# A change to a kernel

A Trainium2 kernel in raw Bass. Each change is traced through the code before it is run; then its result is given, and at the end why.

## The inputs

From the reference program:

~~~python
D_MODEL = 1024
BATCH = 1
SEQ = 256
DEPTH = 2
N_MIXERS = 2
N_GLA_LAYERS = (DEPTH + 1) // 2
N_DIFF_LAYERS = DEPTH // 2
RMS_EPS = 1e-6
GLA_HEADS = 4
GLA_DK = D_MODEL // 2 // GLA_HEADS
GLA_DV = D_MODEL // GLA_HEADS
GLA_GATE_RANK = 16
GLA_TAU = 16.0
GLA_CHUNK = 64
GLA_QK = GLA_HEADS * GLA_DK
GLA_V = GLA_HEADS * GLA_DV
GLA_IN = 2 * GLA_QK + 2 * GLA_V + GLA_GATE_RANK
DIFF_HEADS = D_MODEL // 128
DIFF_DH = 64
DIFF_DV = 2 * DIFF_DH
DIFF_QK = 2 * DIFF_HEADS * DIFF_DH
DIFF_VW = DIFF_HEADS * DIFF_DV
DIFF_IN = 2 * DIFF_QK + DIFF_VW
ROPE_DIMS = DIFF_DH // 4
ROPE_THETA = 500000.0
Q_BLOCK = 128
PEER_HEADS = 8
PEER_NKEYS = 128
PEER_N_EXPERTS = PEER_NKEYS * PEER_NKEYS
PEER_DKEY = 128
PEER_TOPK = 16
PEER_TOKEN_BLOCK = 128
kernel_name = "hybrid_gla_diffattn_peer"
_drawn_inputs = setup_inputs
def setup_inputs(seed: int = 0) -> dict:
    key = jax.random.key(seed)
    ks = jax.random.split(key, 24)
    f32 = jnp.float32
    D = D_MODEL
    def nrm(k, shape, scale):
        return jax.random.normal(k, shape, f32) * scale
    x = jax.random.normal(ks[0], (BATCH, SEQ, D), f32)
    positions = jnp.broadcast_to(jnp.arange(SEQ, dtype=jnp.int32)[None, :], (BATCH, SEQ))
    return {
        "x": x,
        "positions": positions,
        "norm_mix": 1.0 + nrm(ks[1], (DEPTH, D), 0.02),
        "norm_ffn": 1.0 + nrm(ks[2], (DEPTH, D), 0.02),
        "norm_final": 1.0 + nrm(ks[3], (D,), 0.02),
        "gla_w_in": nrm(ks[4], (N_GLA_LAYERS, D, GLA_IN), D ** -0.5),
        "gla_w_gate_up": nrm(ks[5], (N_GLA_LAYERS, GLA_GATE_RANK, GLA_QK), GLA_GATE_RANK ** -0.5),
        "gla_b_gate": nrm(ks[6], (N_GLA_LAYERS, GLA_QK), 0.1),
        "gla_norm": 1.0 + nrm(ks[7], (N_GLA_LAYERS, GLA_HEADS, GLA_DV), 0.02),
        "gla_w_out": nrm(ks[8], (N_GLA_LAYERS, GLA_V, D), GLA_V ** -0.5),
        "diff_w_in": nrm(ks[9], (N_DIFF_LAYERS, D, DIFF_IN), D ** -0.5),
        "diff_lambda_q1": nrm(ks[10], (N_DIFF_LAYERS, DIFF_DH), 0.1),
        "diff_lambda_k1": nrm(ks[11], (N_DIFF_LAYERS, DIFF_DH), 0.1),
        "diff_lambda_q2": nrm(ks[12], (N_DIFF_LAYERS, DIFF_DH), 0.1),
        "diff_lambda_k2": nrm(ks[13], (N_DIFF_LAYERS, DIFF_DH), 0.1),
        "diff_norm": 1.0 + nrm(ks[14], (N_DIFF_LAYERS, DIFF_HEADS, DIFF_DV), 0.02),
        "diff_w_out": nrm(ks[15], (N_DIFF_LAYERS, DIFF_VW, D), DIFF_VW ** -0.5),
        "peer_w_query": nrm(ks[16], (DEPTH, D, PEER_HEADS * 2 * PEER_DKEY), D ** -0.5),
        "peer_sub_keys": nrm(ks[17], (DEPTH, PEER_HEADS, 2, PEER_NKEYS, PEER_DKEY), PEER_DKEY ** -0.5),
        "peer_u": nrm(ks[18], (DEPTH, PEER_N_EXPERTS, D), D ** -0.5),
        "peer_v": nrm(ks[19], (DEPTH, PEER_N_EXPERTS, D), PEER_HEADS ** -0.5),
    }
def setup_inputs(seed=0):
    import zlib
    import numpy as np
    out = dict(_drawn_inputs(seed))
    spreads = {}
    factors = {'norm_final': 3.006, 'diff_lambda_q1': 6.422, 'diff_norm': 3.406}
    for name, (base, spread) in spreads.items():
        noise = np.random.default_rng([zlib.crc32(name.encode()), seed]).standard_normal(out[name].shape)
        drawn = base * np.exp(spread * noise) if base else spread * noise
        out[name] = __import__('jax').numpy.asarray(drawn.astype(out[name].dtype))
    for name, factor in factors.items():
        out[name] = (out[name] * factor).astype(out[name].dtype)
    return out
~~~

## The kernel

This version passes the check below. Parts that the changes do not touch are left out, as marked.

~~~python
import math
from contextlib import ExitStack
import numpy as np
import concourse.bass as bass
from concourse import mybir
P = 128
D = 1024
KD = D // P
SEQ = 256
NT = SEQ // P
EPS = 1e-6
NEG = -3.0e38
# ... lines 13 to 15 left out
DH, DDH, DDV = 8, 64, 128
ROPE, THETA = 16, 500000.0
PH, NK, TOPK = 8, 128, 16
HP = 2 * PH
SLOTS = PH * TOPK
PICKS = NT * SLOTS
NEXP = NK * NK
DIAGS = 8
LIST = 2 * TOPK
LISTS = SLOTS // LIST
TILES = 2 * NT
ROWS = TILES * SLOTS
FILL_NS = 1000
START = (0, 128, 256, 384)
BASE = (134, 262)
FINAL = 434
LANDED = 4
# ... lines 33 to 42 stand in the diff
FFN_T = OUT_END[1] + 1
# ... lines 44 to 55 stand in the diff
UNITS = (("q", 0), ("q", 1), ("k", 0), ("k", 1), ("v", 0), ("v", 1), ("r", 0), ("r", 1), ("v", 2), ("out", 0),
         ("out", 1), ("query", 0), ("v", 3), ("scores", 0), ("r", 2), ("r", 3), ("out", 2), ("out", 3), ("query", 1), ("scores", 1), ("query", 2),
# ... lines 58 to 64 stand in the diff
SUM_T = [n + LANDED + SUM_LAG for n in range(ROWS)]
WBLK = KD * 512
A_Q, A_K, A_V, A_R, A_HX, A_KEYT = 24576, 25600, 26624, 28672, 28672, 30720
A_WQ = 8192
A_AT, A_ST, A_KN = (2560, 0), (3072, 512, 1536), 4096
A_QRY, A_SC = 2560, (3072, 3584, 0, 512)
A_HN, A_CAND, A_EQ = 26624, 28672, 29184
A_FIRST = (28928, 29440)
L_GG, L_TS, L_TI, L_TIF, L_BS, L_BP, L_PAF, L_IJ, L_SM, L_END = 0, 256, 320, 384, 448, 480, 512, 576, 640, 644
# ... lines 74 to 86 left out
ROW = 2 * D
# ... lines 88 to 90 left out
def homes():
    home, turn, before, last, used = [], [], [], {}, {}
    for n in range(ROWS):
        if n < len(FIRST):
            at = FIRST[n]
        elif n < SLOTS:
            at = EARLY[(n - len(FIRST)) % len(EARLY)]
        else:
            at = LATE[(n - SLOTS) % len(LATE)]
# ... lines 100 to 106 left out
SUMMED = [n for n in range(ROWS) if n not in ADDED]
# ... lines 108 to 111 left out
def trunk_kernel(nc, x, x_t, gains_t, positions, norm_ffn, norm_final,
# ... lines 113 to 116 left out
    i32, u32 = mybir.dt.int32, mybir.dt.uint32
    ALU, ACT, AX = mybir.AluOpType, mybir.ActivationFunctionType, mybir.AxisListType
    ctx = ExitStack()
    with ctx:
# ... lines 121 to 123 left out
        def S(name):
            if name not in sems:
                sems[name] = ctx.enter_context(nc.semaphore(name))
            return sems[name]
        arena = sb("arena", [P, 32768])
        h = sb("h", [P, NT, D])
        hnT = sb("hnT", [P, NT, KD, P])
        raw = sb("raw", [P, 4, D])
# ... lines 132 to 135 left out
        hrows = sb("hrows", [P, NT, D])
        gains = sb("gains", [P, 60])
        stat = sb("stat", [P, 66])
        gate_up = hrows[0:GRANK, 1, 0:GH * GDK]
        gate_low = hrows[0:GRANK, 1, GH * GDK:GH * GDK + SEQ]
        pos_i = sb("pos_i", [P, NT], i32)
        w_glr = sb("w_glr", [P, KD, GRANK])
        g_e3 = sb("g_e3", [P, D])
        work = sb("work", [P, 8 * D])
# ... lines 145 to 157 left out
        ST_SS, ST_V, ST_Y, ST_T, ST_DEC, ST_Y0 = 0, 8, 16, 24, 32, 64
# ... lines 159 to 163 left out
        def half_block(n, k):
            place = half_at(n)
            if place == "work3":
                return x1(X_KEPT, k * 512, 512) if k < 2 else words[:, D + (k - 2) * 512:D + (k - 1) * 512]
            return ar(place + k * 512, 512)
        def x1(unit, off=0, n=D):
            return work[:, unit * D + off:unit * D + off + n]
# ... lines 171 to 185 left out
        def u_row(n):
            return pair(n)[:, 0:D]
        def v_row(n):
            return pair(n)[:, D:ROW]
# ... lines 190 to 197 left out
        def _(sp):
# ... lines 199 to 208 left out
            sp.dma_start(hrows[:, 1, :], norm_ffn[0].rearrange("(a n) -> a n", a=1).broadcast_to([P, D])
# ... lines 210 to 219 left out
            def load_halves(m, first, w, blocks):
                for j in range(2 * blocks):
                    n = HALVES * m + first + j
                    if n == 0:
                        sp.wait_ge(S("listed"), NT * LISTS)
                    if n % HALVES in KEPT:
                        if m:
                            continue
                        if KEPT[n] in EARLY:
                            sp.wait_ge(S("v_used"), summed_to(max(p for p in range(SLOTS) if HOME[p] == KEPT[n])))
# ... lines 230 to 232 left out
                    if half_at(n) == "work3":
                        for at0, part in ((0, x1(X_KEPT)), (D, words[:, D:2 * D])):
                            sp.dma_start(part, w[j // 2][:, c0 + at0:c0 + at0 + D]
# ... lines 236 to 244 left out
            sp.dma_start(out[0, 0:P, :], ar(A_FINAL, D)).then_inc(S("out_stored"), 16)
            sp.wait_ge(S("out_ready"), 2)
            sp.dma_start(out[0, P:2 * P, 0:512], ar(A_FINAL + D, 512)).then_inc(S("out_stored"), 16)
# ... lines 248 to 250 left out
        def _(pool):
# ... lines 252 to 277 left out
            for n in range(ROWS - APART):
# ... lines 279 to 292 left out
                if n == SLOTS:
# ... lines 294 to 299 left out
                pool.indirect_dma_start(
                    pair(n), None, table,
                    bass.IndirectOffsetOnAxis(ap=places[:, o:o + 1].bitcast(u32), axis=0)
                    ).then_inc(S(f"pair_loaded_{HOME[n]}"), 16)
            half_rows = peer_uv.rearrange("l e (w d) -> (l e w) d", w=2)
            for n in range(ROWS - APART, ROWS):
                pool.wait_ge(S("v_used"), summed_to(BEFORE[n]))
                o = n - (ROWS - APART)
                pool.indirect_dma_start(
                    u_row(n), None, half_rows,
                    bass.IndirectOffsetOnAxis(ap=apart_u[:, o:o + 1].bitcast(u32), axis=0)
                    ).then_inc(S(f"u_loaded{n}"), 16)
            for n in range(ROWS - APART, ROWS):
                o = n - (ROWS - APART)
                pool.indirect_dma_start(
                    v_row(n), None, half_rows,
                    bass.IndirectOffsetOnAxis(ap=apart_v[:, o:o + 1].bitcast(u32), axis=0)
                    ).then_inc(S(f"pair_loaded_{HOME[n]}"), 16)
        @block.tensor
        def _(pe):
# ... lines 320 to 393 left out
            def gla_kv(n):
# ... lines 395 to 402 left out
                for hh in range(GH):
                    o = (2, 0, 0)[n] * BANK + hh * GDV
                    last = nc.tensor.matmul(
                        bank_all[:, o:o + GDV],
                        arena[r0:r0 + GCH, A_KN + (m * GH + hh) * P:A_KN + (m * GH + hh + 1) * P],
                        arena[r0:r0 + GCH, A_V + m * D + hh * GDV:A_V + m * D + (hh + 1) * GDV],
                        start=True, stop=True)
                last.then_inc(S("kv_done"), 1)
            def gla_out(m):
# ... lines 412 to 416 left out
                for hh in range(GH):
                    o = 2 * BANK + hh * GDV
                    nc.tensor.matmul(bank_all[:, o:o + GDV], ar(A_AT[m] + hh * P, P), ar(A_V + m * D + hh * GDV, GDV),
# ... lines 420 to 428 left out
            def o_transposes(m):
# ... lines 430 to 432 left out
                for k in range(KD):
# ... lines 434 to 436 left out
                    last = nc.tensor.transpose(bank_all[:, c:c + P], ar(A_R + m * D + k * P, P), ident[:])
# ... lines 438 to 455 left out
            def query(m, b, beside=None):
# ... lines 457 to 460 left out
                for g in range(4):
                    for k in range(KD):
                        if n in QUERY_T:
                            at(QUERY_T[n] + query_ticks(n) * (KD * g + k + 1) / (4 * KD))
                        last = nc.tensor.matmul(dst[:, g * P:(g + 1) * P], query_block(b)[:, k * 512 + g * P:k * 512 + (g + 1) * P],
                                                ar(A_HN + m * D + k * P, P), start=(k == 0), stop=(k == KD - 1))
# ... lines 467 to 478 left out
            def expert_sum(n):
                tile = n // SLOTS
                if n % SLOTS == 0 and tile >= NT:
# ... lines 482 to 487 left out
                for half in range(2):
                    last = nc.tensor.matmul(bank(2 * (tile % NT) + half),
                                            diags[:, slot * P:(slot + 1) * P],
                                            v_row(n)[:, half * 512:(half + 1) * 512],
                                            start=(n == SUMMED[0] or n % SLOTS == 0), stop=(n % SLOTS == SLOTS - 1))
                    if n == ROWS - 1 and half == 0:
# ... lines 494 to 496 left out
            def at(t):
                nonlocal summed
                while summed < ROWS and SUM_T[summed] < int(t):
                    if summed not in ADDED:
                        expert_sum(summed)
                    summed += 1
# ... lines 503 to 527 left out
            def diff(m, t):
                def scores(n):
                    hh = n % DH
                    if n % DH:
# ... lines 532 to 540 left out
                def attn_transposes(n):
                    pe.wait_ge(S("attn_ready"), n + 1)
                    if n >= 2:
                        pe.wait_ge(S("attnT_ready"), n - 1)
                    for kt in range(m + 1):
                        last = nc.tensor.transpose(bank(2 * m + n % 2)[:, kt * P:(kt + 1) * P],
                                                   x1(X_ATT, n % 2 * 256 + kt * P, P), ident[:])
                    last.then_inc(S("attn_transposed"), 1)
                def outputs(n):
                    hh = n % DH
                    pe.wait_ge(S("attnT_ready"), n + 1)
                    for kt in range(m + 1):
                        last = nc.tensor.matmul(bank_all[:, 4 * BANK + hh * P:4 * BANK + (hh + 1) * P],
                                                x1(X_ATT, 512 + n % 2 * 256 + kt * P, P),
                                                ar(A_DV + kt * D + hh * DDV, DDV),
# ... lines 556 to 570 stand in the diff
                pe.wait_ge(S("mix_rows"), m + 1)
                if m == 0:
                    pe.wait_ge(S("scores_out"), 4 * NT)
                turn(x1(X_HX), 4, "mix_turned")
                at(t + IN_T)
                pe.wait_ge(S("mix_T"), m + 1)
                for b in range(6):
                    if b == 4:
# ... lines 579 to 581 left out
                    if b > 3:
                        pe.wait_ge(S("in1_evicted"), 6 * m + b - 1)
                    block1(t + IN_END[b] - KD * IN_STEP, bank((6, 7, 4, 5, 4, 5)[b]))
                at(t + IN_END[5])
                pe.wait_ge(S("rope_ready"), 2 * m + 2)
                pe.wait_ge(S("q_T"), m + 1)
                turn(x1(X_K), 6, "k_turned")
                at(t + ATT_T)
# ... lines 590 to 595 stand in the diff
                at(t + OUT_T + 1)
                pe.wait_ge(S("o1_T"), m + 1)
                for b in range(2):
                    block1(t + OUT_END[b] - KD * IN_STEP, bank(4 + b))
                gain_rows(G_FFN + KD, 6, "gains_spread")
                at(t + FFN_T + 3)
                pe.wait_ge(S("ffn1_rows"), m + 1)
                turn(hrows[:, m, :], 6, "ffn1_turned")
# ... lines 604 to 682 left out
            at(QUERY_T[2])
# ... lines 684 to 691 left out
            at(QUERY_T[7] + QUERY_TICKS + 2)
# ... lines 693 to 699 left out
        def _(act):
# ... lines 701 to 706 left out
            def root(n, width):
                act.wait_ge(S("mean_ready"), n)
                A(stat[:, ST_T:ST_T + width], stat[:, ST_V:ST_V + width], ACT.Sqrt).then_inc(S("root_ready"), 1)
            def hx_rows():
                act.preload_act_table(ACT.Sqrt)
                act.wait_ge(S("x0_loaded"), 16)
                A(raw[:, 0, :], h[:, 0, :], ACT.Square, accum_out=stat[:, ST_SS:ST_SS + 1]
                  ).then_inc(S("squares_summed"), 1)
                root(1, NT)
# ... lines 716 to 741 left out
            def first_scores_out(half):
                if half == 0:
                    act.wait_ge(S("scale_ready"), 3)
# ... lines 745 to 769 left out
            def squared(m):
                return ar(A_HN + D, D) if m else spare[:, 0:D]
            def o_squares(m):
                act.wait_ge(S("gla_o_done"), m + 1)
                for hh in range(GH):
                    last = A(squared(m)[:, hh * GDV:(hh + 1) * GDV],
                             bank_all[:, 2 * BANK + hh * GDV:2 * BANK + (hh + 1) * GDV], ACT.Square,
                             accum_out=stat[:, ST_SS + hh:ST_SS + hh + 1])
                last.then_inc(S("o_squares"), 1)
            def o_root(m):
                act.preload_act_table(ACT.Sqrt)
                root(2 + 2 * m, GH)
# ... lines 782 to 787 left out
            def squares2(m):
                act.wait_ge(S("out_out"), 2 * m + 2)
                A(squared(m), h[:, m, :], ACT.Square, accum_out=stat[:, ST_SS:ST_SS + 1]
                  ).then_inc(S("squares_summed"), 1)
                root(3 + 2 * m, 1)
# ... lines 793 to 798 left out
            def hn2_turned(half):
                act.wait_ge(S("hn2_transposed"), half + 1)
                A(ar(A_HN + D + half * 512, 512), bank(2 + half), ACT.Copy).then_inc(S("hn2T_ready"), 1)
# ... lines 802 to 829 left out
            def at(t):
                nonlocal ticks, acted, raised
                while ticks < int(t):
                    while raised < TILES * LISTS and needed_at(raised) <= ticks:
                        gate_exps(raised)
                        raised += 1
                    while acted < ROWS and acted + LANDED <= ticks:
                        expert_weight(acted)
                        acted += 1
                    ticks += 1
            def evicted(dst, src, done, scale=1.0):
                A(dst, src, ACT.Copy, scale=scale).then_inc(S(done), 1)
            def gained1(turned, m, b, gain, done):
                act.wait_ge(S(turned), m + 1)
                for k in range(KD):
# ... lines 845 to 854 stand in the diff
                if n >= 2:
                    act.wait_ge(S("attn_ready"), n - 1)
                for half in range(2):
                    last = A(x1(X_P, n % 2 * 512 + half * 256, w), x1(X_S, n % 2 * 512 + half * 256, w), ACT.Exp,
                             bias=stat[:, 52 + (n % 2) * 2 + half:53 + (n % 2) * 2 + half],
                             accum_out=stat[:, 56 + (n % 2) * 2 + half:57 + (n % 2) * 2 + half])
# ... lines 861 to 888 stand in the diff
                    at(t + IN_END[b])
                    act.wait_ge(S("half_used"), 24 * m + 2 * (b + 1))
                    evicted(x1((X_Q, X_K)[b // 2], b % 2 * 512, 512) if b < 4 else ar(A_DV + m * D + b % 2 * 512, 512),
                            bank((6, 7, 4, 5, 4, 5)[b]), "in1_evicted", DDH ** -0.5 if b < 2 else 1.0)
                    if b == 4:
                        act.wait_ge(S("q_turned"), m + 1)
                        evicted(x1(X_QT), bank(6, 2), "q_T")
                act.wait_ge(S("k_turned"), m + 1)
# ... lines 897 to 907 stand in the diff
                for b in range(4):
                    at(t + Q_END[b])
                    act.wait_ge(S("half_used"), 24 * m + 16 + 2 * (b + 1))
                    evicted(x1(X_QRY, b * 512, 512), bank(4 + b), "qry1_evicted")
                    at(t + Q_END[b] + (2 if b < 3 else 1))
                    act.wait_ge(S("scores1_done"), 4 * m + b + 1)
                    evicted(x1(X_SC, b * 512, 512), bank(4 + b), "sc1_evicted")
            def rows_copied():
# ... lines 916 to 960 left out
            at(QUERY_T[1] + query_ticks(1))
            query_out(1)
            scores_out(1)
            at(QUERY_T[2] + query_ticks(2))
# ... lines 965 to 968 left out
            for n in range(3, 4 * NT):
                at(QUERY_T[n] + 4)
                scores_out(n - 1)
                at(QUERY_T[n] + query_ticks(n))
                query_out(n)
            at(QUERY_T[7] + QUERY_TICKS + 2)
            scores_out(4 * NT - 1)
            for m in range(NT):
                layer1(m)
# ... lines 978 to 984 stand in the diff
            act.wait_ge(S("h_updated"), 7)
            A(x1(X_HX, 0, 512), h[:, 1, 0:512], ACT.Square, accum_out=stat[:, ST_SS:ST_SS + 1]
              ).then_inc(S("squares_summed"), 1)
            act.wait_ge(S("h_updated"), 8)
            A(x1(X_HX, 512, 512), h[:, 1, 512:1024], ACT.Square, accum_out=stat[:, ST_SS + 1:ST_SS + 2]
              ).then_inc(S("squares_summed"), 1)
            root(13, 1)
            act.wait_ge(S("last_gained"), 1)
            act.wait_ge(S("scale_ready"), 13)
            A(ar(A_FINAL + D + 512, 512), x1(X_K, 0, 512), ACT.Copy, scale=stat[:, ST_Y:ST_Y + 1]
              ).then_inc(S("last_scaled"), 1)
            act.wait_ge(S("last_scaled"), 1)
            act.dma_start(out[0, P:2 * P, 512:1024], ar(A_FINAL + D + 512, 512)).then_inc(S("last_stored"), 16)
        @block.vector
        def _(dve):
            V = nc.vector
            chain = 0
            def link(ins):
                nonlocal chain
                chain += 1
                ins.then_inc(S("dve_chain"), 1)
                dve.wait_ge(S("dve_chain"), chain)
            def rsqrt(ss, v, y, t, n, width, roots):
                V.tensor_scalar(stat[:, v:v + n], stat[:, ss:ss + n], 1.0 / width, EPS, ALU.mult, ALU.add
                                ).then_inc(S("mean_ready"), 1)
                dve.wait_ge(S("mean_ready"), roots)
                dve.wait_ge(S("root_ready"), roots)
                link(V.reciprocal(stat[:, y:y + n], stat[:, t:t + n]))
                link(V.scalar_tensor_tensor(out=stat[:, t:t + n], in0=stat[:, y:y + n], scalar=-0.5,
                                            in1=stat[:, y:y + n], op0=ALU.mult, op1=ALU.mult))
# ... lines 1015 to 1020 stand in the diff
                dve.wait_ge(S("x1_loaded"), 16)
                link(V.tensor_tensor_reduce(out=raw[:, 1, :], in0=h[:, 1, :], in1=h[:, 1, :], scale=1.0,
                                            scalar=0.0, op0=ALU.mult, op1=ALU.add,
                                            accum_out=stat[:, ST_SS + 1:ST_SS + 2]))
                dve.wait_ge(S("squares_summed"), 1)
                rsqrt(ST_SS, ST_V, ST_Y, ST_T, NT, D, 1)
                dve.wait_ge(S("ident_ready"), 1)
                for m in range(NT):
                    V.tensor_scalar(ar(A_HX + m * P, P), ident[:], stat[:, ST_Y + m:ST_Y + m + 1], None, ALU.mult
# ... lines 1030 to 1040 left out
            def gla_z():
                dve.wait_ge(S("gate_done"), 1)
                for hh in range(GH):
                    last = V.tensor_scalar(g_z[:, hh * SEQ:(hh + 1) * SEQ], bank_all[:, hh * SEQ:(hh + 1) * SEQ],
                                           gains[:, G_BG + hh:G_BG + hh + 1], None, ALU.add)
                last.then_inc(S("z_ready"), 1)
            def gla_ones():
                link(V.memset(g_ones, 1.0))
                link(V.memset(chunked(g_ones)[:, :, 0], 0.0))
            def gla_scan():
                dve.wait_ge(S("z_ready"), 1)
                dve.wait_ge(S("ln_ready"), 1)
                link(V.scalar_tensor_tensor(out=g_z, in0=g_z, scalar=0.0, in1=g_t, op0=ALU.min, op1=ALU.subtract))
                link(V.tensor_tensor_scan(g_cum, g_ones, g_z, 0.0, ALU.mult, ALU.add))
# ... lines 1055 to 1069 left out
            def gla_causal():
                for m in range(NT):
                    link(V.memset(ar(A_AT[m], GH * P), 0.0))
                dve.wait_ge(S("const"), 3)
                for m in range(NT):
                    dve.wait_ge(S("aT_done"), m + 1)
                    for hh in range(GH):
                        last = V.copy_predicated(ar(A_AT[m] + hh * P, P), causalT[:].bitcast(i32),
                                                 bank_all[:, (m * GH + hh) * P:(m * GH + hh + 1) * P])
                    last.then_inc(S("aT_ready"), 1)
            def gla_state(n):
# ... lines 1081 to 1085 left out
                for hh in range(GH):
                    last = V.scalar_tensor_tensor(
                        out=ar(A_ST[n] + hh * GDV, GDV), in0=ar(A_ST[n - 1] + hh * GDV, GDV),
                        scalar=stat[:, ST_DEC + hh * NCH + n:ST_DEC + hh * NCH + n + 1],
                        in1=bank_all[:, hh * GDV:(hh + 1) * GDV], op0=ALU.mult, op1=ALU.add)
                last.then_inc(S("states_ready"), 1)
            def o_rows(m):
                dve.wait_ge(S("o_squares"), m + 1)
                rsqrt(ST_SS, ST_V, ST_Y, ST_T, GH, GDV, 2 + 2 * m)
                for hh in range(GH):
                    o = ar(A_R + m * D + hh * GDV, GDV)
                    if hh % 2 == 0:
                        dve.wait_ge(S("r_out"), 2 * m + hh // 2 + 1)
                    last = V.scalar_tensor_tensor(
                        out=o, in0=bank_all[:, 2 * BANK + hh * GDV:2 * BANK + (hh + 1) * GDV],
                        scalar=stat[:, ST_Y + hh:ST_Y + hh + 1], in1=o, op0=ALU.mult, op1=ALU.mult)
# ... lines 1102 to 1109 left out
            def add_out(m, half):
# ... lines 1111 to 1113 left out
                V.tensor_tensor(hs, hs, bank(unit_bank("out", n)), ALU.add).then_inc(S("out_out"), 1)
            def hn2_rows(m):
                y = ST_Y if m else ST_Y0
                dve.wait_ge(S("squares_summed"), 2 + m)
                rsqrt(ST_SS, ST_V, y, ST_T, 1, D, 3 + 2 * m)
# ... lines 1119 to 1129 left out
            inv = [float(np.float32(THETA) ** np.float32(-i / ROPE)) for i in range(0, ROPE, 2)]
            two_pi = 2 * math.pi
            c1 = 6.28125
            c2 = float(np.float32(np.round((two_pi - c1) * 2 ** 20) / 2 ** 20))
            c3 = float(np.float32(two_pi - c1 - c2))
# ... lines 1135 to 1137 left out
            def angles():
                dve.wait_ge(S("pos_loaded"), 16)
                link(V.tensor_copy(early[:, posf:posf + NT], pos_i[:]))
# ... lines 1141 to 1143 left out
                link(last)
            def reduced(s):
                r, k, a = rt[:, 16 * s:16 * s + 16], early[:, kk + 16 * s:kk + 16 * s + 16], early[:, ang:ang + 16]
                link(V.tensor_scalar(k, a, 1 / two_pi, 0.25 * s, ALU.mult, ALU.add))
                link(V.tensor_scalar(k, k, magic, None, ALU.add))
                link(V.tensor_scalar(k, k, magic, None, ALU.subtract))
                link(V.scalar_tensor_tensor(out=r, in0=k, scalar=-c1, in1=a, op0=ALU.mult, op1=ALU.add))
                link(V.scalar_tensor_tensor(out=r, in0=k, scalar=-c2, in1=r, op0=ALU.mult, op1=ALU.add))
                link(V.scalar_tensor_tensor(out=r, in0=k, scalar=-c3, in1=r, op0=ALU.mult, op1=ALU.add))
                link(V.tensor_scalar(r, r, math.pi / 2 * s, 3.1415925, ALU.add, ALU.min))
                link(V.tensor_scalar(r, r, -3.1415925, None, ALU.max))
                if s:
                    V.memset(rt[:, 32:64], 0.0).then_inc(S("angles_ready"), 1)
            def lam_dots():
                dve.wait_ge(S("lam_loaded"), 64)
                for s in range(2):
                    link(V.tensor_tensor_reduce(out=early[:, 512:576], in0=early[:, 256 + 128 * s:320 + 128 * s],
                                                in1=early[:, 320 + 128 * s:384 + 128 * s], scale=1.0, scalar=0.0,
                                                op0=ALU.mult, op1=ALU.add, accum_out=stat[:, 48 + s:49 + s]))
                V.memset(stat[:, 60:61], 0.0).then_inc(S("lam_dots"), 1)
            def minus_lambda():
                dve.wait_ge(S("lam_exps"), 1)
                link(V.tensor_tensor(stat[:, 61:62], stat[:, 50:51], stat[:, 51:52], ALU.subtract))
                link(V.tensor_scalar(stat[:, 61:62], stat[:, 61:62], lam_init, -1.0, ALU.add, ALU.mult))
            def rope(src, m):
# ... lines 1169 to 1176 left out
                link(V.tensor_tensor(t[3], a, cs(0), ALU.mult))
                V.tensor_tensor(a, t[0], t[1], ALU.subtract)
                V.tensor_tensor(b, t[2], t[3], ALU.add).then_inc(S("rope_ready"), 1)
            def diff(m, t):
                w, first = (m + 1) * P, m * DH
                def mask_and_max(n):
# ... lines 1183 to 1191 left out
                    V.tensor_tensor(s2[:, :, m * P:w], p2[:, :, m * P:w], mask, ALU.add
# ... lines 1193 to 1196 left out
                def combined(n):
                    bf = n % 2
                    dve.wait_ge(S("exp_ready"), n + 1)
                    if n > first:
                        dve.wait_ge(S("attn_ready"), n)
                    link(V.reciprocal(stat[:, 62:64], stat[:, 56 + 2 * bf:58 + 2 * bf]))
                    link(V.tensor_tensor(stat[:, 63:64], stat[:, 63:64], stat[:, 61:62], ALU.mult))
                    second = x1(X_P, bf * 512 + 256, w)
                    link(V.tensor_scalar(second, second, stat[:, 63:64], None, ALU.mult))
                    if n >= 2:
                        dve.wait_ge(S("attn_transposed"), n - 1)
# ... lines 1208 to 1223 stand in the diff
                                           stat[:, ST_Y + hh:ST_Y + hh + 1], 1.0 - lam_init, ALU.mult, ALU.mult)
                last.then_inc(S("o1_rows"), 1)
            def mix_rows(m):
                t = BASE[m]
                at(t + 2 * m)
# ... lines 1229 to 1235 stand in the diff
                at(BASE[m] + IN_END[2 * s + 1] + 1)
                dve.wait_ge(S("in1_evicted"), 6 * m + 2 * s + 2)
                rope((X_Q, X_K)[s], m)
# ... lines 1239 to 1244 stand in the diff
                    hs = h[:, m, b * 512:(b + 1) * 512]
# ... lines 1246 to 1252 stand in the diff
                                       ).then_inc(S("ffn1_rows"), 1)
            steps = 0
            def step(ins):
                nonlocal steps
                steps += 1
                ins.then_inc(S("search_step"), 1)
            def ordered():
                dve.wait_ge(S("search_step"), steps)
            def dot(n):
                if n < ROWS - APART:
                    wait_landed(dve, n)
                else:
# ... lines 1265 to 1271 stand in the diff
                                       scalar=0.0, op0=ALU.mult, op1=ALU.add, accum_out=dots[:, o:o + 1]
                                       ).then_inc(S("u_dotted"), 1)
            def added(n):
                if added_to(n) > 1:
                    dve.wait_ge(S("v_added"), added_to(n) - 1)
                dve.wait_ge(S("weighted"), n + 1)
                o = n % PICKS
                V.scalar_tensor_tensor(out=h[:, 0, :], in0=v_row(n), scalar=weights[:, o:o + 1], in1=h[:, 0, :],
                                       op0=ALU.mult, op1=ALU.add).then_inc(S("v_added"), 1)
            ticks = settled = 0
            def at(t):
                nonlocal ticks, settled
                while ticks < int(t):
                    if 0 <= ticks - LANDED < ROWS:
                        dot(ticks - LANDED)
                    if ticks == ADD_T[0]:
                        add_out(1, 0)
                    if ticks == ADD_T[1]:
                        add_out(1, 1)
                    if ticks == HN2_T:
                        hn2_rows(1)
                    for n in ADDED:
                        if SUM_T[n] == ticks:
                            added(n)
                    while settled < TILES * LISTS and max(needed_at(settled) + GATE_LAG, SETTLE_FIRST) <= ticks:
                        settle(settled)
                        settled += 1
                    ticks += 1
            def tops(off, half):
                return ls(off, 4 * TOPK).rearrange("p (h q k) -> p h q k", h=2, q=2)[:, :, half, :]
            def search(tile, b):
                t = SEARCH[tile * LISTS + b]
                at(t)
                first = tile % NT * SLOTS + b * LIST
# ... lines 1306 to 1311 left out
                def two_rounds(n, ns, src, top, idx):
                    for r in range(2):
                        for kind in range(3 if r == 0 else 2):
                            for j in range(n):
# ... lines 1316 to 1321 left out
                                if j == n - 1:
                                    step(last)
                            used(n * ns)
                            ordered()
                if tile < NT:
                    dve.wait_ge(S("scores_out"), tile * LISTS + b + 1)
                    sc, cand, e = scores_of(b), ar(A_CAND, 2 * 256), ar(A_EQ, 2 * 256)
                else:
                    dve.wait_ge(S("sc1_evicted"), tile * LISTS - 7 + b)
                    sc, cand, e = x1(X_SC, 4 * b * NK, 4 * NK), x1(X_CAND, 0, 2 * 256), x1(X_CAND, 512, 2 * 256)
                ts, ti, tif = L_TS, L_TI, L_TIF
                two_rounds(4, 260, lambda j: sc[:, j * NK:(j + 1) * NK],
                           lambda j, r: ls(ts + j * TOPK + 8 * r, 8),
                           lambda j, r: ls(ti + j * TOPK + 8 * r, 8).bitcast(u32))
                step(V.tensor_copy(ls(tif, 4 * TOPK), ls(ti, 4 * TOPK).bitcast(u32)))
                s1 = tops(L_TS, 0).unsqueeze(3).broadcast_to([P, 2, TOPK, TOPK])
                s2 = tops(L_TS, 1).unsqueeze(2).broadcast_to([P, 2, TOPK, TOPK])
                step(V.tensor_tensor(cand.rearrange("p (h a b) -> p h a b", h=2, a=TOPK), s1, s2, ALU.add))
                used(800)
                ordered()
                bs, bp, gg = L_BS, L_BP, L_GG + first
                two_rounds(2, 410, lambda j: cand[:, j * 256:(j + 1) * 256],
                           lambda j, r: ls(bs + j * TOPK + 8 * r, 8),
                           lambda j, r: ls(bp + j * TOPK + 8 * r, 8).bitcast(u32))
# ... lines 1346 to 1350 left out
                pu = ls(bp, LIST).bitcast(u32)
                V.tensor_scalar(ls(pa, LIST).bitcast(u32), pu, 4, None, ALU.logical_shift_right)
                step(V.tensor_scalar(ls(pa + LIST, LIST).bitcast(u32), pu, 15, None, ALU.bitwise_and))
                used(600)
                ordered()
                step(V.tensor_copy(ls(paf, 2 * LIST), ls(pa, 2 * LIST).bitcast(u32)))
                e3 = e.rearrange("p (s k) -> p s k", k=TOPK)
                e4 = e.rearrange("p (h s k) -> p h s k", h=2, s=TOPK)
                for half in range(2):
                    ordered()
                    step(V.tensor_tensor(e3, ls(paf + half * LIST, LIST).unsqueeze(2).broadcast_to([P, LIST, TOPK]),
# ... lines 1362 to 1364 left out
                    step(V.tensor_tensor(e4, e4, tops(L_TIF, half).unsqueeze(2).broadcast_to([P, 2, TOPK, TOPK]),
# ... lines 1366 to 1368 left out
                    step(V.tensor_reduce(ls(ij + half * LIST, LIST), e3, AX.X, ALU.add))
                    used(600)
                ordered()
                step(V.tensor_scalar(ls(ij, LIST), ls(ij, LIST), float(NK), float(tile // NT * NEXP), ALU.mult, ALU.add))
                ordered()
                if first + LIST == PICKS and tile == TILES - 1:
                    step(V.tensor_tensor(twice, ls(ij + LIST - APART, APART), ls(ij + 2 * LIST - APART, APART), ALU.add))
                    ordered()
                    step(V.tensor_scalar(apart_u.bitcast(i32), twice, 2.0, 0.0, ALU.mult, ALU.add))
                    step(V.tensor_scalar(apart_v.bitcast(i32), twice, 2.0, 1.0, ALU.mult, ALU.add))
                    ordered()
                V.tensor_tensor(places[:, first:first + LIST].bitcast(i32), ls(ij, LIST), ls(ij + LIST, LIST),
                                ALU.add).then_inc(S("listed"), 1)
            def first_search(j):
# ... lines 1383 to 1385 left out
                def two_rounds(row, src, top, idx):
                    for r in range(2):
                        for kind in range(3 if r == 0 else 2):
                            for i in row:
                                t8, i8 = ls(top + i * TOPK + 8 * r, 8), ls(idx + i * TOPK + 8 * r, 8).bitcast(u32)
# ... lines 1391 to 1396 left out
                            step(last)
# ... lines 1398 to 1400 left out
                step(V.tensor_copy(ls(tif, 2 * TOPK), ls(L_TI + 2 * j * TOPK, 2 * TOPK).bitcast(u32)))
                step(V.tensor_tensor(cand.rearrange("p (a b) -> p a b", a=TOPK),
                                     ls(ts, TOPK).unsqueeze(2).broadcast_to([P, TOPK, TOPK]),
                                     ls(ts + TOPK, TOPK).unsqueeze(1).broadcast_to([P, TOPK, TOPK]), ALU.add))
# ... lines 1405 to 1411 left out
                pu = ls(bp, TOPK).bitcast(u32)
                V.tensor_scalar(ls(L_PA, TOPK).bitcast(u32), pu, 4, None, ALU.logical_shift_right)
                step(V.tensor_scalar(ls(L_PA + TOPK, TOPK).bitcast(u32), pu, 15, None, ALU.bitwise_and))
                ordered()
                step(V.tensor_copy(ls(L_PAF, 2 * TOPK), ls(L_PA, 2 * TOPK).bitcast(u32)))
# ... lines 1417 to 1419 left out
                step(V.tensor_tensor(e3, ls(L_PAF, 2 * TOPK).unsqueeze(2).broadcast_to([P, 2 * TOPK, TOPK]),
                                     iota[:].unsqueeze(1).broadcast_to([P, 2 * TOPK, TOPK]), ALU.is_equal))
                ordered()
                step(V.tensor_tensor(e4, e4, ls(tif, 2 * TOPK).rearrange("p (q k) -> p q k", q=2).unsqueeze(2)
                                     .broadcast_to([P, 2, TOPK, TOPK]), ALU.mult))
                ordered()
                step(V.tensor_reduce(ls(L_IJ, 2 * TOPK), e3, AX.X, ALU.add))
                ordered()
                step(V.tensor_scalar(ls(L_IJ, TOPK), ls(L_IJ, TOPK), float(NK), 0.0, ALU.mult, ALU.add))
                ordered()
                V.tensor_tensor(places[:, c:c + TOPK].bitcast(i32), ls(L_IJ, TOPK), ls(L_IJ + TOPK, TOPK),
                                ALU.add).then_inc(S(("first_listed", "listed")[j]), 1)
            def settle(n):
# ... lines 1433 to 1435 left out
                step(V.tensor_reduce(ls(sm, 2), g3, AX.X, ALU.add))
                ordered()
                step(V.reciprocal(ls(sm + 2, 2), ls(sm, 2)))
# ... lines 1439 to 1441 left out
            def add_experts(tile):
                m = tile % NT
                dve.wait_ge(S("v_used"), summed_to((tile + 1) * SLOTS - 1))
                if tile == 0 and ADDED:
                    dve.wait_ge(S("v_added"), len(ADDED))
                for half in range(2):
                    hs = h[:, m, half * 512:(half + 1) * 512]
                    V.tensor_tensor(hs, hs, bank(2 * m + half), ALU.add).then_inc(S("h_updated"), 1)
            def final(m):
                add_experts(NT + m)
                dve.wait_ge(S("squares_summed"), 8 + m)
                rsqrt(ST_SS, ST_V, ST_Y, ST_T, 1, D, 12 + m)
                dve.wait_ge(S("gains_spread"), NT + 1)
                V.scalar_tensor_tensor(out=ar(A_FINAL + m * D, D), in0=h[:, m, :], scalar=stat[:, ST_Y:ST_Y + 1],
                                       in1=bank(4, 2), op0=ALU.mult, op1=ALU.mult).then_inc(S("out_ready"), 1)
            def final_rows():
                dve.wait_ge(S("half_summed"), 1)
                V.tensor_tensor(h[:, 1, 0:512], h[:, 1, 0:512], bank(2), ALU.add).then_inc(S("h_updated"), 1)
                dve.wait_ge(S("v_used"), summed_to(ROWS - 1))
                V.tensor_tensor(h[:, 1, 512:1024], h[:, 1, 512:1024], bank(3), ALU.add).then_inc(S("h_updated"), 1)
# ... lines 1462 to 1466 left out
                link(V.tensor_tensor(stat[:, ST_SS:ST_SS + 1], stat[:, ST_SS:ST_SS + 1], stat[:, ST_SS + 1:ST_SS + 2], ALU.add))
                rsqrt(ST_SS, ST_V, ST_Y, ST_T, 1, D, 13)
                V.scalar_tensor_tensor(out=ar(A_FINAL + D, 512), in0=h[:, 1, 0:512],
                                       scalar=stat[:, ST_Y:ST_Y + 1], in1=bank(4),
# ... lines 1471 to 1517 left out
            for b in range(LISTS):
# ... lines 1519 to 1527 left out
_OUTS = [((1, SEQ, D), "float32")]
# ... lines 1529 to 1559 left out
~~~

## The check

Each version is built for the chip and then run in the instruction-level simulator with its race detector on. The run must end, and the outputs must be finite and agree with the reference within bounds. A version can fail by a data race, a semaphore race, a deadlock, NaN or inf, wrong values, a read of memory that it has not written, or a refusal by the build. The simulator fills memory that was never written with NaN and refuses most reads of bytes that still belong to an earlier tile.

## Change 1, to the kernel above

~~~diff
--- before.py
+++ after.py
@@ -33,10 +33,12 @@
 APART = 2
 AHEAD = 7
 TICKS = ROWS + LANDED + 4
+COPIED = ROWS - SLOTS + 8
 IN_T, IN_STEP, TURN = 5, 0.65, 1.5
 HEAD = 3
 IN_END = [IN_T + KD * IN_STEP * (b + 1) + (TURN if b > 3 else 0) for b in range(6)]
 ATT_T = IN_END[5] + TURN
+LAG = (1, 2)
 NORM_O = ATT_T + (DH + 1) * HEAD + 1
 OUT_T = NORM_O + 3
 OUT_END = [OUT_T + 1 + KD * IN_STEP * (b + 1) for b in range(2)]
@@ -44,12 +46,13 @@
 Q_T, Q_STEP = FFN_T + 4.5, 0.3
 Q_END = [Q_T + 4 * KD * Q_STEP * (b + 1) for b in range(4)]
 SEARCH_T, PAIR_T = Q_END[0] + 3, 16
-SEARCH = [0, 17, 34, 52, 66, 84, 100, 112] + [t + SEARCH_T + PAIR_T * b for t in BASE for b in range(LISTS)]
+SEARCH = [0, 17, 39, 54, 70, 86, 101, 113] + [t + SEARCH_T + PAIR_T * b for t in BASE for b in range(LISTS)]
+SEARCH[12:] = [t + HEAD for t in SEARCH[12:]]
 SEARCH[10], SEARCH[11] = BASE[1] + 2, BASE[1] + IN_END[1] + 2
 GATE_LAG, SETTLE_FIRST = 4, 5
 FIVE_T = 13
 ADD_T, HN2_T = (8, 13), 15
-QUERY_T, QUERY_TICKS = {1: 11, 2: 20, 3: 28, 4: 42, 5: 57, 6: 74, 7: 90}, 14
+QUERY_T, QUERY_TICKS = {1: 13, 2: 20, 3: 34, 4: 49, 5: 64, 6: 80, 7: 96}, 14
 TURN2_T = 24
 EARLY_T = 6
 O_BANK = (6, 2)
@@ -58,7 +61,7 @@
          ("query", 3), ("scores", 2), ("query", 4), ("scores", 3), ("query", 5), ("scores", 4),
          ("query", 6), ("scores", 5), ("query", 7), ("scores", 6), ("scores", 7))
 def query_ticks(n):
-    return 4 if n <= 2 else QUERY_TICKS
+    return 4 if n == 1 else QUERY_TICKS
 def needed_at(n):
     return START[n // LISTS] + n % LISTS * LIST
 SUM_LAG = 2
@@ -556,15 +559,16 @@
                                                 start=(kt == 0), stop=(kt == m))
                     last.then_inc(S("diff_o_done"), 1)
                 first = m * DH
-                for k in range(DH + 2):
+                lag = LAG[m]
+                for k in range(DH + lag + 1):
                     at(t + HEAD * k)
                     if k < DH:
                         scores(first + k)
-                    if k >= 2:
-                        outputs(first + k - 2)
+                    if k > lag:
+                        outputs(first + k - lag - 1)
                     at(t + HEAD * k + 1)
-                    if 1 <= k <= DH:
-                        attn_transposes(first + k - 1)
+                    if 0 <= k - lag < DH:
+                        attn_transposes(first + k - lag)
             def layer1(m):
                 t = BASE[m]
                 at(t + 3)
@@ -590,6 +594,7 @@
                 pe.wait_ge(S("in1_evicted"), 6 * m + 6)
                 pe.wait_ge(S("k_T"), m + 1)
                 diff(m, t + ATT_T)
+                t += HEAD * m
                 at(t + OUT_T)
                 pe.wait_ge(S("o1_rows"), m + 1)
                 turn(x1(X_O), 6, "o1_turned")
@@ -845,10 +850,9 @@
                     last = A(x1(X_T, k * P, P), bank_all[:, b * BANK + k * P:b * BANK + (k + 1) * P], ACT.Copy,
                              scale=gains[:, gain + k:gain + k + 1])
                 last.then_inc(S(done), 1)
-            def squares1(n, m):
+            def squares1(m):
                 A(x1(X_HX), h[:, m, :], ACT.Square, accum_out=stat[:, ST_SS:ST_SS + 1]
                   ).then_inc(S("squares_summed"), 1)
-                root(n, 1)
             def exps(n, m):
                 w = (m + 1) * P
                 act.wait_ge(S("max_ready"), n + 1)
@@ -861,28 +865,29 @@
                 last.then_inc(S("exp_ready"), 1)
             def diff(m, t):
                 w, first = (m + 1) * P, m * DH
-                for k in range(DH + 1):
+                lag = LAG[m]
+                for k in range(DH + lag):
                     at(t + HEAD * k + 2)
-                    if k < DH:
-                        exps(first + k, m)
-                    if k > 0:
-                        n = first + k - 1
+                    if k < DH and k % lag == lag - 1:
+                        for n in range(first + k - lag + 1, first + k + 1):
+                            exps(n, m)
+                    if k >= lag:
+                        n = first + k - lag
                         act.wait_ge(S("attn_transposed"), n + 1)
-                        if k > 2:
+                        if k > lag + 1:
                             act.wait_ge(S("diff_o_done"), n - 1)
                         evicted(x1(X_ATT, 512 + n % 2 * 256, w), bank(2 * m + n % 2)[:, 0:w], "attnT_ready")
-                at(t + HEAD * (DH + 1) + 1)
+                at(t + HEAD * (DH + lag) + 1)
                 act.wait_ge(S("diff_o_done"), first + DH)
                 for hh in range(DH):
                     last = A(x1(X_SQ, hh * DDV, DDV), bank_all[:, 4 * BANK + hh * DDV:4 * BANK + (hh + 1) * DDV],
                              ACT.Square, accum_out=stat[:, ST_SS + hh:ST_SS + hh + 1])
                 last.then_inc(S("o1_squares"), 1)
-                root(7 + 3 * m, DH)
             def layer1(m):
                 t = BASE[m]
                 at(t + 2 * m)
                 act.wait_ge(S("h_updated"), 2 * (m + 1))
-                squares1(6 + 3 * m, m)
+                squares1(m)
                 at(t + 3)
                 gained1("mix_turned", m, 4, G_MIX + KD, "mix_T")
                 for b in range(6):
@@ -897,11 +902,12 @@
                 A(ar(A_KT, DH * SEQ).rearrange("p (h k) -> p h k", k=SEQ)[:, :, m * P:(m + 1) * P],
                   bank(6, 2).rearrange("p (h k) -> p h k", k=P), ACT.Copy).then_inc(S("k_T"), 1)
                 diff(m, t + ATT_T)
+                t += HEAD * m
                 at(t + OUT_T)
                 gained1("o1_turned", m, 6, G_DIFF, "o1_T")
                 at(t + FFN_T)
                 act.wait_ge(S("out1_added"), 2 * (m + 1))
-                squares1(8 + 3 * m, m)
+                squares1(m)
                 at(t + FFN_T + 3)
                 act.wait_ge(S("ffn1_turned"), m + 1)
                 evicted(x1(X_T), bank(6, 2), "ffn1_T")
@@ -978,7 +984,8 @@
             rows_copied()
             at(FINAL)
             act.wait_ge(S("h_updated"), 6)
-            squares1(12, 0)
+            squares1(0)
+            root(12, 1)
             act.preload_act_table(ACT.Gelu)
             at(TICKS)
             act.preload_act_table(ACT.Sqrt)
@@ -1015,6 +1022,26 @@
                 link(V.tensor_tensor(stat[:, t:t + n], stat[:, t:t + n], stat[:, v:v + n], ALU.mult))
                 V.scalar_tensor_tensor(out=stat[:, y:y + n], in0=stat[:, t:t + n], scalar=1.5,
                                        in1=stat[:, y:y + n], op0=ALU.add, op1=ALU.mult).then_inc(S("scale_ready"), 1)
+                dve.wait_ge(S("scale_ready"), roots)
+            def rsqrt_alone(ss, v, y, t, n, width, roots):
+                whole = stat[:, t:t + n].bitcast(i32)
+                V.tensor_scalar(stat[:, v:v + n], stat[:, ss:ss + n], 1.0 / width, EPS, ALU.mult, ALU.add
+                                ).then_inc(S("mean_ready"), 1)
+                dve.wait_ge(S("mean_ready"), roots)
+                link(V.tensor_scalar(stat[:, t:t + n].bitcast(u32), stat[:, v:v + n].bitcast(u32), 1, None,
+                                     ALU.logical_shift_right))
+                V.tensor_scalar(stat[:, y:y + n].bitcast(i32), whole, -1.0, float(0x5f3759df), ALU.mult, ALU.add
+                                ).then_inc(S("root_ready"), 1)
+                dve.wait_ge(S("root_ready"), roots)
+                for step in range(3):
+                    link(V.scalar_tensor_tensor(out=stat[:, t:t + n], in0=stat[:, y:y + n], scalar=-0.5,
+                                                in1=stat[:, y:y + n], op0=ALU.mult, op1=ALU.mult))
+                    link(V.tensor_tensor(stat[:, t:t + n], stat[:, t:t + n], stat[:, v:v + n], ALU.mult))
+                    last = V.scalar_tensor_tensor(out=stat[:, y:y + n], in0=stat[:, t:t + n], scalar=1.5,
+                                                  in1=stat[:, y:y + n], op0=ALU.add, op1=ALU.mult)
+                    if step < 2:
+                        link(last)
+                last.then_inc(S("scale_ready"), 1)
                 dve.wait_ge(S("scale_ready"), roots)
             def hx_rows():
                 link(V.memset(ar(A_HX + NT * P, P), 1.0))
@@ -1208,16 +1235,17 @@
                     V.scalar_tensor_tensor(out=x1(X_ATT, bf * 256, w), in0=x1(X_P, bf * 512, w), scalar=stat[:, 62:63],
                                            in1=second, op0=ALU.mult, op1=ALU.add
                                            ).then_inc(S("attn_ready"), 1)
-                for k in range(DH + 1):
+                lag = LAG[m]
+                for k in range(DH + lag):
                     at(t + HEAD * k)
-                    if k > 0:
-                        combined(first + k - 1)
+                    if k >= lag:
+                        combined(first + k - lag)
                     at(t + HEAD * k + 1)
                     if k < DH:
                         mask_and_max(first + k)
-                at(t + HEAD * (DH + 1) + 2)
+                at(t + HEAD * (DH + lag) + 2)
                 dve.wait_ge(S("o1_squares"), m + 1)
-                rsqrt(ST_SS, ST_V, ST_Y, ST_T, DH, DDV, 7 + 3 * m)
+                rsqrt_alone(ST_SS, ST_V, ST_Y, ST_T, DH, DDV, 7 + 3 * m)
                 for hh in range(DH):
                     last = V.tensor_scalar(x1(X_O, hh * DDV, DDV),
                                            bank_all[:, 4 * BANK + hh * DDV:4 * BANK + (hh + 1) * DDV],
@@ -1229,7 +1257,7 @@
                 add_experts(m)
                 at(t + 1)
                 dve.wait_ge(S("squares_summed"), 4 + 2 * m)
-                rsqrt(ST_SS, ST_V, ST_Y, ST_T, 1, D, 6 + 3 * m)
+                rsqrt_alone(ST_SS, ST_V, ST_Y, ST_T, 1, D, 6 + 3 * m)
                 V.tensor_scalar(x1(X_HX), h[:, m, :], stat[:, ST_Y:ST_Y + 1], None, ALU.mult
                                 ).then_inc(S("mix_rows"), 1)
             def turned(m, s):
@@ -1239,6 +1267,7 @@
             def attended(m):
                 t = BASE[m]
                 diff(m, t + ATT_T)
+                t += HEAD * m
                 for b in range(2):
                     at(t + OUT_END[b])
                     dve.wait_ge(S("half_used"), 24 * m + 14 + 2 * b)
@@ -1246,7 +1275,7 @@
                     V.tensor_tensor(hs, hs, bank(4 + b), ALU.add).then_inc(S("out1_added"), 1)
                 at(t + FFN_T + 1)
                 dve.wait_ge(S("squares_summed"), 5 + 2 * m)
-                rsqrt(ST_SS, ST_V, ST_Y, ST_T, 1, D, 8 + 3 * m)
+                rsqrt_alone(ST_SS, ST_V, ST_Y, ST_T, 1, D, 8 + 3 * m)
                 dve.wait_ge(S("gains_spread"), m + 1)
                 V.scalar_tensor_tensor(out=hrows[:, m, :], in0=h[:, m, :], scalar=stat[:, ST_Y:ST_Y + 1],
                                        in1=bank(6, 2), op0=ALU.mult, op1=ALU.mult
@@ -1265,7 +1294,7 @@
                     dve.wait_ge(S(f"u_loaded{n}"), 16)
                 o = n % PICKS
                 normed = hrows[:, o // SLOTS, :]
-                if n >= ROWS - SLOTS:
+                if n >= COPIED:
                     dve.wait_ge(S("rows_copied"), 1)
                     normed = bank(6, 2)
                 V.tensor_tensor_reduce(out=u_row(n), in0=u_row(n), in1=normed, scale=1.0,
~~~

### Trace

1. The diff, in order:
- `COPIED = 392` and `LAG = (1, 2)` are new constants.
- `SEARCH` gets later starts; entries 12 to 15 shift by `HEAD`.
- `QUERY_T` moves later, and query 2 takes 14 ticks instead of 4.
- PE `diff` places outputs and transposes by `lag`; it touches `X_ATT`, banks `2*m + n%2`, `attn_ready`, `attnT_ready` and `diff_o_done`.
- PE, ACT and DVE apply `t += HEAD * m` after `diff`.
- ACT `squares1` loses `root`, and `diff` loses `root(7 + 3 * m, DH)`; `root(12, 1)` becomes explicit.
- ACT `diff` takes the exps of tile 1 in pairs.
- `rsqrt_alone` is new on DVE, over `stat`, `mean_ready`, `root_ready` and `scale_ready`; it replaces `rsqrt` for roots 6 to 11.
- DVE `diff` shifts `combined` by `lag`.
- `dot` reads `hrows` for rows 384 to 391 and `bank(6, 2)` from 392.

2. m = 0, lag 1. PE runs k = 0..9, outputs `first + k - 2` from k = 2, transposes `first + k - 1` for k = 1..8. On ACT `k % 1 == 0` always holds and the range has one n; `k > 2` guards the wait as before. This is the old schedule exactly.

3. m = 1, first = 8, lag 2. PE runs k = 0..10: scores 8..15 at k 0..7, transposes 8..15 at k 2..9, outputs 8..15 at k 3..10. ACT runs k = 0..9: exps in pairs at k = 1, 3, 5, 7 and evictions at k = 2..9. DVE runs k = 0..9: `combined` at k 2..9, `mask_and_max` at k 0..7. Every n occurs once on each engine.

4. Does pairing make a cycle? At k = 1 ACT needs `max_ready` 10, from DVE's `mask_and_max(9)` at k = 1, with no `combined` before it. At k = 3 `exps(11)` needs `max_ready` 12 and `attn_ready` 10. DVE's k = 3 is `combined(9)`, which needs only `exp_ready` 10, from ACT's k = 1, and `attn_transposed` 8, from tile 0; then `mask_and_max(11)`. Neither depends on ACT's k = 3. At k = 7 `exps(15)` needs `combined(13)`, whose exps came at k = 5. The last evictions, 14 and 15, follow transposes at PE k = 8 and 9. No cycle shows. The waits inside `scores` and the head of `mask_and_max` are left out.

5. Are two slots still enough? `mask_and_max(10)` reuses `X_S` slot 0 after `combined(8)` waited for `exp_ready` 9, so `exps(8)` has read it. `exps(10)` overwrites `X_P` slot 0 and stat 56 after `attn_ready` 9. `combined(10)` overwrites `X_ATT` slot 0 after `attn_transposed` 9. Transposes of 10 overwrite bank 2 after `attnT_ready` 9. The eviction of 10 at k = 4 has `k > 3` and waits `diff_o_done` 9; those of 8 and 9 need outputs 6 and 7, finished before tile 0's `o1_squares`. Each reuse is held by a count.

6. Banks 2 and 3 in tile 1's attention: ATT_T is 39.2, so k = 10 falls near 262 + 39.2 + 30 = 331. Expert sums of tile 2 use banks 0 and 1; tile 3 starts its sums at tick 390. No overlap comes from the three extra ticks.

7. Removing `root` drops ACT's wait on `mean_ready`. Can ACT overwrite `ST_SS` before DVE has read it? After root 6, ACT's next writer is the `diff` squares, behind `mix_turned`, itself behind `mix_rows`, which DVE increments after its `scale_ready` wait. After root 7, the next `squares1` waits `out1_added`, later on DVE than root 7. After root 8, `squares1(1)` waits `h_updated` 4, later on DVE. The replaced order exists by another path each time.

8. Counts: ACT roots 1 to 5 are each waited for by DVE before it goes on. DVE then supplies `root_ready` 6 to 11, one per `rsqrt_alone`, waiting each. ACT's `root(12, 1)` waits `mean_ready` 12, which only the `final(0)` mean can reach, after root 11. No threshold can be met by another increment. `squares_summed` stays at one per `squares1`, and the waits 4, 5, 6, 7, 8 still match.

9. Arithmetic of `rsqrt_alone`: the u32 shift by 1 is a raw-bit shift, exact as the Trainium skill's page on DVE scalar operands and raw-bit mode states. The i32 step then runs in fp32: about 5.3e8 times -1 plus 1.597e9, rounded to some tens of units in 1.06e9, and written as an integer. That disturbs the bit guess by about 1e-5 relative, far below its own 3.4 %. Three Newton steps give about 1.7e-3, 4e-6, then rounding level. Each dependent op has a `link` or semaphore wait, which the skill's VectorE page requires for a same-engine read-after-write. The last step leaves its `link` out and is waited by `scale_ready`. The loop name `step` is local and not called there.

10. Rows 384 to 391: `o = 128..135`, so `normed` is `hrows[:, 1, :]`. DVE wrote it at tick near 262 + 3 + 83.6 = 349 under `ffn1_rows`; these rows' offsets come from a search of scores made from it, so the landed wait orders the read. Dot 392 falls at tick 396. ACT's last score eviction is at 262 + 3 + 125.5 + 1 = 391.5, just before `rows_copied()`; reaching it needs weights to about 386, thus dots at ticks to 390, none needing the copy. No deadlock there, and the banks 6 and 7 are free by then.

11. Search starts against score evictions. ACT's `scores_out(n - 1)` comes at `QUERY_T[n] + 4`: 38, 53, 68, 84, 100, and the last at 112. Searches 2 to 7 start at 39, 54, 70, 86, 101, 113. Each follows. For the last tile, search 12 starts at 364.7 and takes about 15 ticks, ending near 380; dot 384 falls at tick 388. Search 13 starts at 380.7 with `sc1_evicted` 6 due near 373. Searches 14 and 15 end long before rows 448 and 480.

12. Query 2 now spans ticks 20 to 34 while `TURN2_T` is 24. PE sums during it reach row 27; ACT reaches `at(34)` before evicting query 2, with weights to row 29, and search 1's scores were out at tick 17. So PE can finish and ACT proceeds. The lines around PE's `at(QUERY_T[2])` and ACT's following eviction are left out; nothing printed needs the turned tile 1 before query 4 at 49.

13. Forecast: the riskiest new access is the paired `exps(n)` overwriting `X_P` two heads at a time; `act.wait_ge(S("attn_ready"), n - 1)` closes it, and DVE's lag-2 order keeps that wait reachable. The residual risk is a schedule cycle in the unseen query lines. A pass is expected.

Verdict before the run: it passes the check (chance of passing: 80 in 100).

### Result

The version passed the check. It also gave the right result on a Trainium2 chip.

## Why change 1 passed

A near version deadlocked:

~~~text
DeadlockException: Deadlock detected!
simulate(): machine quiescent with 15 timeline(s) still parked — deadlock:
  Core 0: DVE waits for ACT, ACT waits for DVE.
  Core 0: DVE is stuck at I-12691 (CustomDveAnt, kernel.py:1299): rows_copied (Sem250) is 0 and must be >= 1. ACT I-9177 (Activation, kernel.py:923) would add 1, but comes 18 instructions after I-9148, where ACT is stuck.
  Core 0: ACT is stu
~~~

From that version to this one:

~~~diff
--- before.py
+++ after.py
@@ -34,4 +34,5 @@
 AHEAD = 7
 TICKS = ROWS + LANDED + 4
+COPIED = ROWS - SLOTS + 8
 IN_T, IN_STEP, TURN = 5, 0.65, 1.5
 HEAD = 3
@@ -1294,5 +1295,5 @@
                 o = n % PICKS
                 normed = hrows[:, o // SLOTS, :]
-                if n >= ROWS - SLOTS:
+                if n >= COPIED:
                     dve.wait_ge(S("rows_copied"), 1)
                     normed = bank(6, 2)
~~~

The place where the two versions differ is the switch of `normed` from `hrows` to `bank(6, 2)` in `dot`. The code's tick arithmetic decides it.

For m = 1, `t += HEAD * m` moves ACT's last `at(t + Q_END[b] + (2 if b < 3 else 1))` from 262 + 126.5 to 265 + 126.5 = 391.5. `at` therefore runs ticks up to 390. Since `acted + LANDED <= ticks`, it must issue `expert_weight` up to row 386 before `rows_copied()`. In the kernel before the change the same call was `at` 388.5, ticks to 387, row 383; the limit `ROWS - SLOTS` = 384 just sufficed.

The near version keeps that limit. Dot 384 then waits for `rows_copied`, while ACT must first weigh row 384, whose dot (and `settle(12)`, at the same DVE tick) cannot pass. The message says exactly this: DVE waits for `rows_copied`, which ACT adds 18 instructions after I-9148, where it is stuck on DVE. The DVE event ACT waits for is cut off; row 384's dot or settle is likely.

`if n >= COPIED:` with 392 lets dots 384 to 391 read `hrows[:, 1, :]`, the same normed rows. Only rows to 386 must precede the copy, so five rows are spare.

The trace in hindsight. The forecast was right. Step 10 decided it: weights to 386, dots at ticks to 390, first copied read at row 392; the recount agrees. It did not name the old limit of 384 as the cycle that `COPIED` avoids, and step 13 put the greatest risk in the paired exps instead.

Step 4 is false in "needs only `exp_ready` 10": `combined(9)` also waits for `attn_ready` 9, which DVE's own `combined(8)` gives, so no cycle follows.

Steps 10 and 12 leaned on left-out lines: the bodies of `expert_weight` and `rows_copied`, and PE's code after `at(QUERY_T[2])`. Step 11's 15 ticks per search is an estimate. The simulator pass settles the doubts about cycles in step 12; the chip gave the right result too.

To carry over. When a change delays one engine's scripted ticks, recompute the last row that engine must process before it signals, and check that the other engine's wait for that signal begins at a later row.
